# A change to a kernel

A Trainium2 kernel in raw Bass. Each change is traced through the code before it is run; then its result is given, and at the end why.

## The inputs

From the reference program:

~~~python
D_MODEL = 2048
BATCH = 1
SEQ = 256
DEPTH = 1
MEM_LEN = 256
MIX_W = D_MODEL
LRU_W = MIX_W // 4
LRU_BLOCKS = 4
LRU_CONV = 4
LRU_C = 8.0
ML_W = 3 * MIX_W // 8
ML_HEADS = 4
ML_DH = ML_W // ML_HEADS
ML_QKV_BLOCK = 4
ML_CONV = 4
ML_CHUNK = 128
MO_W = MIX_W - LRU_W - ML_W
MO_HEADS = 6
MO_DH = MO_W // MO_HEADS
MOBA_BLOCK = 256
MOBA_TOPK = 3
MOBA_Q_CHUNK = 16
XA_HEADS = 4
XA_DH = 128
XA_W = XA_HEADS * XA_DH
RMS_EPS = 1e-6
LN_EPS = 1e-5
NEG_INF = -1e30
SPLIT_SIZES = (LRU_W, LRU_W, ML_W, ML_W, ML_W, ML_HEADS, ML_HEADS, MO_W, MO_W, MO_W, MO_W)
IN_COLS = sum(SPLIT_SIZES)
SPLIT_POINTS = tuple(int(v) for v in np.cumsum(SPLIT_SIZES)[:-1])
DEPTH_2 = 2
GRID_W = 64
CTX_LEN = 256
N_MIXERS = 2
N_POOL_LAYERS = (DEPTH_2 + N_MIXERS - 1) // N_MIXERS
N_MLA_LAYERS = DEPTH_2 // N_MIXERS
POOL_WIDTH = D_MODEL
POOL_GROUPS = 4
POOL_GROUP_DIM = POOL_WIDTH // POOL_GROUPS
POOL_WINDOWS = (2, 4, 8, 16)
MLA_HEADS = 16
Q_LORA_RANK = 512
KV_LORA_RANK = 512
Q_BLOCK = 128
def setup_inputs(seed=0):
    out = dict(first_inputs(seed))
    for name, value in second_inputs(seed + 1).items():
        if name != "x":
            out[name + "_2"] = value
    return out
def setup_inputs(seed=0):
    import zlib
    import numpy as np
    out = dict(_drawn_inputs(seed))
    spreads = {}
    factors = {'mix_norm_g': 2.87,
     'lru_ba': 8.0,
     'lru_bx': 8.0,
     'ml_conv_b': 5.031,
     'ml_bi': 64.0,
     'ml_norm_g': 7.864,
     'xa_norm_g': 8.0,
     'mem_norm_g': 8.0,
     'ada_b_2': 3.274,
     'pool_b_grp_2': 8.0,
     'mla_q_norm_2': 3.429}
    for name, (base, spread) in spreads.items():
        noise = np.random.default_rng([zlib.crc32(name.encode()), seed]).standard_normal(out[name].shape)
        drawn = base * np.exp(spread * noise) if base else spread * noise
        out[name] = jnp.asarray(drawn.astype(out[name].dtype))
    for name, factor in factors.items():
        out[name] = (out[name] * factor).astype(out[name].dtype)
    return out
~~~

## The kernel

This version passes the check below. Parts that the changes do not touch are left out, as marked.

~~~python
from contextlib import ExitStack
import numpy as np
import concourse.bass as bass
from concourse import mybir
F32 = mybir.dt.float32
F32R = mybir.dt.float32r
ACT = mybir.ActivationFunctionType
ALU = mybir.AluOpType
AX = mybir.AxisListType
P = 128
T = 256
D = 2048
KD = D // P
GW = 512
KC = 4
RMS_EPS = 1e-6
LN_EPS = 1e-5
NEG = -1e30
# ... lines 19 to 25 stand in the diff
        self.tiles = tiles
        self.seqs = seqs
        self.kind = kind
        self.stride = stride
        self.width = width or tiles * P
        self.pack = pack
        self.half = half
# ... lines 33 to 58 stand in the diff
    m = lambda ap: ap.rearrange("j (k p) -> (j k) p", p=P)
    return [
        ("mem_g", v(a["mem_norm_g"][0]), 16), ("mix_g", v(a["mix_norm_g"][0]), 16),
# ... lines 62 to 73 left out
LX, LZ, U, O, Z, G = 40, 44, 48, 54, 60, 66
XAK, XAV = 32, 36
MQ, MK, MV, MZ = 40, 46, 52, 58
CT0 = 16
YT0 = 32
# ... lines 79 to 82 left out
class Steps:
    def __init__(self, sem, order):
        self.sem, self.order, self.done = sem, {key: n + 1 for n, key in enumerate(order)}, 0
        self.chain = None
    def inc(self, ins, *key):
        self.done += 1
        assert self.order[key] == self.done, (key, self.order[key], self.done)
        ins.then_inc(self.sem, 1)
        if self.chain:
            self.chain.wait_ge(self.sem, self.done)
    def wait(self, eng, *key):
        eng.wait_ge(self.sem, self.order[key])
def build(nc, a, out):
    w_in, w_out = a["w_in"][0], a["w_out"][0]
    wq, wkv, wo = a["xa_wq"][0], a["xa_wkv"][0], a["xa_wo"][0]
    pw_in, pw_out = a["pool_w_in_2"][0], a["pool_w_out_2"][0]
    mw_in, mw_out, mw_uq, mw_ukv = a["mla_w_in_2"][0], a["mla_w_out_2"][0], a["mla_w_uq_2"][0], a["mla_w_ukv_2"][0]
    kv = Product("kv", wkv, 4, 2, 4, 1, "copy1", half=1, dest=XAK)
    win_a = Product("win_a", w_in, 4, 6, 4, 1, "copy1", dest=LX)
    win_b = Product("win_b", w_in, 4, 1, 3, 1, "copy1", dest=LX + 24, col0=6 * GW)
    win_c = Product("win_c", w_in, 4, 6, 4, 1, "copy1", dest=MQ, col0=3336)
    mixo = Product("mixo", w_out, 4, 4, 4, 1, "add1", half=1, dest=0)
    xq = Product("xq", wq, 4, 1, 4, 1, "copy1", dest=40)
# ... lines 106 to 132 stand in the diff
        p.unit0 = unit
        unit += p.ada * p.chunks * p.groups
    assert unit == 4 * 48
    ctx = ExitStack()
    with ctx:
        def sb(name, shape, dt=F32):
            return ctx.enter_context(nc.sbuf_tensor(name, shape, dt))
        def sem(name):
            return ctx.enter_context(nc.semaphore(name))
        all_steps = []
        def steps(name, order):
            st = Steps(sem(name), order)
            all_steps.append((name, st))
            return st
        BIG = sb("big", [P, NB, T])
        XS = sb("operand", [P, KD, 2, 2 * T], F32R)
        PS = sb("operand_small", [P, KC, 2, 2 * T], F32R)
        RAW = sb("raw", [P, 2, KC, GW])
        HI = sb("w_high", [P, 2, KC, GW], F32R)
        LO = sb("w_low", [P, 2, KC, GW], F32R)
# ... lines 153 to 157 left out
        V, place, at = {}, {}, 0
        for name, _, n in VEC:
# ... lines 160 to 172 left out
        small = sb("small", [P, 64])
        EPS = small[:, 60:61]
        EPSLN = small[:, 61:62]
        PB = [ctx.enter_context(nc.psum_tensor(f"bank{i}", [P, 512], F32)) for i in range(8)]
        raw_ready = [sem("raw_ready0"), sem("raw_ready1")]
        hi_ready, lo_ready, chunk_done, tile_done = sem("hi_ready"), sem("lo_ready"), sem("chunk_done"), sem("tile_done")
        half_moved, dve_freed, act_freed = sem("half_moved"), sem("bank_freed_dve"), sem("bank_freed_act")
        gate_ready, resid = sem("gate_ready"), sem("residual_step")
        ada_loaded = [sem("ada_loaded0"), sem("ada_loaded1")]
        ada_summed, ada_moved = sem("ada_summed"), sem("ada_moved")
        ada_link = sem("ada_link")
        freed = {"dve": dve_freed, "act": act_freed}
        consts_in, vec_in, tok_in, tok_free = sem("consts_in"), sem("vec_in"), [sem(f"tok_in{n}") for n in range(4)], sem("tok_free")
        setup_done, silu_c = sem("setup_done"), sem("silu_c")
        tr_done, tr_free = sem("transposed"), sem("transpose_moved")
        sq_ready, sq_used, std_ready = sem("squares_ready"), sem("squares_summed"), sem("std_ready")
        hf_ready, xh_ready, xs_ready, norm_link = sem("normed"), sem("operand_high"), sem("operand_ready"), sem("norm_link")
        norm_done, out_done = sem("norm_done"), sem("out_done")
        dch, ach = sem("dve_chain"), sem("act_chain")
        S = {}
        def named(*names):
            for n in names:
                S[n] = sem(n)
        tiles = lambda t0, n=1: BIG[:, t0:t0 + n, :]
        tile = lambda t: BIG[:, t, :]
        block = ctx.enter_context(nc.Block())
        def sp_chunk(sp, p, i, j):
            c, w = p.chunk0 + j, p.chunks * i
            if isinstance(i, int):
                c, w = c + w, 0
# ... lines 203 to 209 stand in the diff
            u0 = p.unit0 + p.ada * j + q
            uw = p.ada * p.chunks * i
            if isinstance(i, int):
                u0, uw = u0 + uw, 0
            part, us = u0 % 4, u0 % 2
# ... lines 215 to 221 stand in the diff
        def sp_group(sp, p, i):
            for j in range(p.chunks):
                sp_chunk(sp, p, i, j)
                for q in range(p.ada):
# ... lines 226 to 241 left out
        def act_high(act, p, i, j):
            c, w = p.chunk0 + j, p.chunks * i
            if isinstance(i, int):
                c, w = c + w, 0
            slot = c % 2
            act.wait_ge(raw_ready[slot], 16 * (c // 2 + 1) + 8 * w)
            if c >= 2 or not isinstance(i, int):
                act.wait_ge(chunk_done, c + w - 1)
            for view in packed(p):
                ins = nc.scalar.activation(view(HI, slot, False), view(RAW, slot, True), ACT.Copy)
            ins.then_inc(hi_ready, 1)
        def dve_low(dve, p, i, j):
            c, w = p.chunk0 + j, p.chunks * i
            if isinstance(i, int):
                c, w = c + w, 0
            slot = c % 2
            dve.wait_ge(hi_ready, c + w + 1)
            for view in packed(p):
                ins = nc.vector.tensor_sub(view(LO, slot, False), view(RAW, slot, True), view(HI, slot, False).bitcast(F32))
            ins.then_inc(lo_ready, 1)
        def wait_tile(eng, p, i, n):
            if n < p.tiles - 1:
                eng.wait_ge(tile_done, p.tile0 + n + 1 + (p.tiles - 1) * i)
            else:
                eng.wait_ge(chunk_done, p.chunk0 + p.chunks + p.chunks * i)
        def dest_ap(p, i, n):
            if isinstance(p.dest, list):
                if p.seqs == 1:
                    return tile(p.dest[n])
                return BIG[:, p.dest[n]:p.dest[n] + 2, :].rearrange("p a t -> p (a t)")
            if isinstance(p.dest, tuple):
                where, t0 = p.dest
                if where == "pool_u":
                    return UPAD[:, n]
                if where == "kr":
                    return KRT[:, :]
                base = YT0 + 2 * (t0 + n)
                if isinstance(i, int):
                    base += 2 * p.tiles * i
                    return BIG[:, base:base + 2, :].rearrange("p a t -> p (a t)")
                return BIG[:, bass.ds(base + 2 * p.tiles * i, 2), :].rearrange("p a t -> p (a t)")
            base = p.dest + n
            if isinstance(i, int):
                return BIG[:, base + p.tiles * i, :]
            return BIG[:, bass.ds(base + p.tiles * i, 1), :].rearrange("p a t -> p (a t)")
        def act_evac(act, p, i, only=None):
# ... lines 288 to 326 stand in the diff
                if isinstance(i, int):
                    u0, uw = u0 + uw, 0
                part, us = u0 % 4, u0 % 2
                dve.wait_ge(ada_loaded[us], 16 * (u0 // 2 + 1) + 8 * uw)
                if part == 0 and (u0 >= 4 or not isinstance(i, int)):
                    dve.wait_ge(ada_summed, u0 // 4 + (0 if isinstance(i, int) else (p.ada * p.chunks // 4) * i))
                for k in range(KC):
                    for v in range(2):
                        if part == 0 and k == 0:
                            ins = nc.vector.tensor_scalar(ACC[:, v], ARAW[:, us, k], SC[:, v, 0:1], None, ALU.mult)
                        else:
                            dve.wait_ge(ada_link, 8 * u0 + 2 * k + v - 1 + 8 * uw)
                            ins = nc.vector.scalar_tensor_tensor(ACC[:, v], ARAW[:, us, k],
                                                                 SC[:, v, part * KC + k:part * KC + k + 1], ACC[:, v],
                                                                 ALU.mult, ALU.add)
                        ins.then_inc(ada_link, 1)
# ... lines 343 to 351 left out
        def act_ada(act, b, w=0, bank=4):
            act.wait_ge(ada_summed, b + 1 + w)
            nc.scalar.activation(AD[:, bass.ds(4 * b + 4 * w, 4)], PB[bank][:, 0:4], ACT.Copy).then_inc(ada_moved, 1)
        def ada_ready(p, i, j):
            done = p.ada * (j + (p.chunks * i if isinstance(i, int) else 0))
            if not p.ada or done % 4 or (done == 0 and isinstance(i, int)):
                return None
            return (p.unit0 + done) // 4 - 1
        def pe_chunk(pe, p, i, j, only=None):
            c, w = p.chunk0 + j, p.chunks * i
            if isinstance(i, int):
                c, w = c + w, 0
            slot = c % 2
# ... lines 365 to 398 stand in the diff
                half += p.tiles * p.groups
            elif p.kind == "add1":
# ... lines 401 to 408 stand in the diff
                for g in range(1, p.groups):
                    sp_group(sp, p, g)
        PRIMED = {"in_mem": [kv], "in_x": [win_a], "mfinish": [win_c], "moba": [mixo], "norm_xa": [xq], "cross": [xo],
                  "pre0": [pu[3]], "pre1": [ckv], "latent0": [uq[0]], "pairs": [mo]}
        for ps in PRIMED.values():
# ... lines 414 to 418 left out
        def unprimed(p, i, j):
            return not isinstance(i, int) or p.chunks * i + j >= p.primed
        def act_product(act, p, former=None, last=True, extra=None):
# ... lines 422 to 443 left out
        def dve_product(dve, p, former=None, last=True, extra=None):
# ... lines 445 to 459 left out
        def pe_product(pe, p, ready=None):
# ... lines 461 to 498 left out
        def src_tiles(n, k, count=1):
            t0, st = n["src"]
# ... lines 501 to 589 left out
        for index, n in enumerate(norms.values()):
# ... lines 591 to 637 left out
        ends = {"pe": sem("stage_end_pe"), "act": sem("stage_end_act"), "dve": sem("stage_end_dve")}
# ... lines 639 to 647 left out
        def dve_log1p(dve, st, y, t, z, z2, out_):
# ... lines 649 to 659 left out
            for c in (15, 13, 11, 9, 7, 5, 3):
                st.wait(dve, last)
                last = f"h{c}"
# ... lines 663 to 734 left out
        def act_lru(act):
# ... lines 736 to 748 left out
            for b in range(4):
                lru_act.wait(act, "q", b)
                lru_act.inc(s(ra(b), ra(b), ACT.Exp, scale=-1.0), "a", b)
            for b in range(4):
                lru_dve.wait(act, "q2", b)
# ... lines 754 to 760 stand in the diff
            n0 += n
        def act_split(act, name, k, src, dst):
            nc.scalar.activation(dst, src, ACT.Copy).then_inc(split_hi, 1)
        def dve_split(dve, name, k, src, dst, hi):
            dve.wait_ge(split_hi, splits[name] + k + 1)
            nc.vector.tensor_sub(dst, src, hi.bitcast(F32)).then_inc(split_lo, 1)
        def rows(t):
# ... lines 768 to 772 left out
        fg_in, sel_in, lw_in = sem("forget_rows_in"), sem("sel_in"), sem("lru_w_in")
# ... lines 774 to 1021 left out
                act_split(act, "ml", i, tile(Z + i), XS[:, 4 + i, 0, T:2 * T])
# ... lines 1023 to 1032 left out
                dve_split(dve, "ml", i, tile(Z + i), XS[:, 4 + i, 1, T:2 * T], XS[:, 4 + i, 0, T:2 * T])
# ... lines 1034 to 1066 left out
        xa_att = Attn("cross", 4, 40, XAK, XAV, False, 44, False)
# ... lines 1068 to 1102 left out
        def act_attn(act, A):
# ... lines 1104 to 1127 left out
        def dve_attn(dve, A):
# ... lines 1129 to 1165 left out
                dve_split(dve, "mo" if A.gates else "xo", h, tile(A.outs + h), XS[:, off + h, 1, T:2 * T],
                          XS[:, off + h, 0, T:2 * T])
        ADV = AD[:, :].rearrange("p (f v) -> p f v", v=2)
        md = sem("modulation_step")
        mdc = [0]
        def dve_mods(dve, l):
            v = nc.vector
            for w in range(2):
                v.tensor_tensor(MODS[:, 2 + w, :], ADV[:, 48 * l:48 * l + 16, w], V[f"ada_b{l}"][:, 0:16], ALU.add).then_inc(md, 1)
                v.tensor_tensor(MODS[:, w, :], ADV[:, 48 * l + 16:48 * l + 32, w], V[f"ada_b{l}"][:, 16:32], ALU.add).then_inc(md, 1)
                mdc[0] += 2
                dve.wait_ge(md, mdc[0])
                v.scalar_tensor_tensor(MODS[:, w, :], MODS[:, w, :], 1.0, V[f"pre{l}"], ALU.add, ALU.mult).then_inc(md, 1)
                mdc[0] += 1
        def dve_gates(dve, l):
            v = nc.vector
            for w in range(2):
                v.tensor_tensor(MODS[:, 4 + w, :], ADV[:, 48 * l + 32:48 * l + 48, w], V[f"ada_b{l}"][:, 32:48], ALU.add).then_inc(md, 1)
                mdc[0] += 1
                dve.wait_ge(md, mdc[0])
                v.tensor_tensor(MODS[:, 4 + w, :], MODS[:, 4 + w, :], V[f"post{l}"], ALU.mult).then_inc(md, 1)
                mdc[0] += 1
        flat = BIG[:, :, :].rearrange("p a t -> p (a t)")
# ... lines 1189 to 1272 stand in the diff
        RTMP = tile(62)
        KRT = BIG[:, 76:78, :].rearrange("p a t -> p (a t)")
        rope_in = sem("rope_in")
# ... lines 1276 to 1280 left out
        def order(first, early, late):
# ... lines 1282 to 1318 left out
        before = lambda j, u, n: divmod(4 * j + u - n, 4)
        def pe_pairs(pe):
            def scores(a, u):
                h, qt = u // 2, u % 2
                bank, r = PB[5 + u % 2], slice(64 * h, 64 * h + 64)
# ... lines 1324 to 1350 left out
            for j in range(10):
                products_on, a = j < 8, j - 1
                att = 0 <= a < 8
                def product(p, n):
                    if products_on:
                        if p is ukv and n == 3 and j:
                            pe.wait_ge(ada_moved, 40 + j)
                        pe_chunk(pe, p[j], 0, 0, only=n)
# ... lines 1359 to 1533 left out
        def pe_out(pe):
            last = norms["post1"]
# ... lines 1536 to 1546 left out
        def act_out(act):
            act_norm(act, norms["post1"])
            for n in range(8):
                k4, h = n // 2, n % 2
                act.wait_ge(out_t, n + 1)
                nc.scalar.activation(OUTT[:, h, 512 * k4:512 * (k4 + 1)], PB[5 + n % 2][:, :], ACT.Copy).then_inc(out_c, 1)
# ... lines 1553 to 1559 left out
        STAGES = ["in_mem", "kv", "in_x", "win_ab", "lru", "mgates", "mproj", "mheads", "mfinish", "win_c", "moba", "mixo",
                  "norm_xa", "xq", "cross", "xo", "final", "pre0", "pools",
                  "post0", "pre1", "latents", "latnorm",
# ... lines 1563 to 1569 stand in the diff
                if DEBUG_STOP == name:
                    name = "dump"
                if loads:
# ... lines 1573 to 1593 left out
        def _(sp):
# ... lines 1595 to 1602 left out
            for p in products[3:]:
# ... lines 1604 to 1608 left out
                if p is uq[0]:
                    sp_pairs(sp)
                    continue
# ... lines 1612 to 1622 stand in the diff
                if name.endswith("_act"):
                    st.chain = act
            def in_mem(act):
# ... lines 1626 to 1634 left out
            def final(act):
                act_norm(act, norms["final"])
                act_turn(act, 2)
            def pre0(act):
                prime(act, "pre0", act_high)
                act_norm(act, norms["pre0"], norms["pre0c"])
            def lru(act):
# ... lines 1642 to 1644 left out
                    act_split(act, "lru", b, tile(LX + b), XS[:, b, 0, T:2 * T])
            def loads(name):
# ... lines 1647 to 1650 left out
                    act.dma_start(LW[:, 4:8], a["lru_wx"][0].rearrange("g i o -> i g o")).then_inc(lw_in, 16)
                if name == "win_c":
# ... lines 1653 to 1658 stand in the diff
                    act.dma_start(ROT, a["rot"]).then_inc(rope_in, 16)
# ... lines 1660 to 1666 stand in the diff
        @block.vector
        def _(dve):
# ... lines 1669 to 1678 left out
            def pre0(dve):
# ... lines 1680 to 1683 left out
            def post0(dve):
# ... lines 1685 to 1687 left out
            def pre1(dve):
# ... lines 1689 to 1694 left out
            def lru(dve):
                dve_lru(dve)
                for b in range(4):
                    dve_split(dve, "lru", b, tile(LX + b), XS[:, b, 1, T:2 * T], XS[:, b, 0, T:2 * T])
# ... lines 1699 to 1705 stand in the diff
        def _(pe):
            def turn_norm(q, *names):
                def go(pe):
                    if q is not None:
                        pe_turn(pe, q)
                    for n in names:
                        pe_norm(pe, norms[n])
                return go
# ... lines 1714 to 1718 left out
            def final(pe):
                pe_norm(pe, norms["final"])
                pe.wait_ge(std_ready, norms["final"]["index"] + 1)
                pe_turn(pe, 2)
            def lru(pe):
                pe.wait_ge(lw_in, 32)
                pe_lru(pe)
# ... lines 1726 to 1732 stand in the diff
def constants():
    p = np.arange(P)
    t = np.arange(T)
    dist = t[None, :] - t[:, None]
    freqs = 10000.0 ** (-np.arange(16, dtype=np.float32) / np.float32(16))
    pos = np.stack([t // 64, t % 64]).astype(np.float32)
    axis, part, f = (p % 64) // 32, (p % 32) // 16, p % 16
    ang = pos[axis, :] * freqs[f].astype(np.float32)[:, None]
# ... lines 1741 to 1750 stand in the diff
        "mlmask": np.where(p[:, None] <= p[None, :], 0.0, NEG).astype(np.float32),
# ... lines 1752 to 1758 stand in the diff
    from concourse.bass_utils import run_bass_kernel_spmd
    nc = bacc.Bacc("TRN2", target_bir_lowering=False, num_devices=1, dynamic_dma_scratch_size=1024)
# ... lines 1761 to 1769 left out
~~~

## The check

Each version is built for the chip and then run in the instruction-level simulator with its race detector on. The run must end, and the outputs must be finite and agree with the reference within bounds. A version can fail by a data race, a semaphore race, a deadlock, NaN or inf, wrong values, a read of memory that it has not written, or a refusal by the build. The simulator fills memory that was never written with NaN and refuses most reads of bytes that still belong to an earlier tile. The race detector takes semaphore waits and drains, with what follows from them, as order. Queue order serves between TensorE's matmuls and transposes, except in the row-tile case below; on another engine it does not order a compute instruction's write after an earlier compute instruction's read, whatever the distance. It also counts as data races, when nothing orders them, two engines on one PSUM bank and 32-partition quadrant, reads included; two matmuls from different row tiles of one tiling mode into one bank and quadrant; and two Pool instructions in which different Q7 cores both read or both write the same 16 partitions, the cores being counted from each operand's start partition. A wait on an engine's compute instruction covers its earlier compute instructions. Most reads of SBUF or PSUM bytes last written under another tensor's name are refused, padding included.

## Change 1, to the kernel above

~~~diff
--- before.py
+++ after.py
@@ -19,7 +19,7 @@
 DEBUG_STOP = None
 class Product:
     def __init__(self, name, w, chunks, groups, tiles, seqs, kind, k_groups=1, stride=GW, width=None, pack=None,
-                 half=0, src="xs", dest=None, col0=0):
+                 half=0, src="xs", dest=None, col0=0, korder=None, banks=8):
         self.name, self.w = name, w
         self.chunks = chunks
         self.groups = groups
@@ -33,26 +33,28 @@
         self.src = src
         self.dest = dest
         self.col0 = col0
+        self.korder = korder or list(range(chunks))
+        self.banks = banks
         self.primed = 0
+RING = [0, 1, 2, 3, 5, 6, 7]
 def plan(steps):
-    chunk = tile = 0
-    dve_free = act_free = 0
-    bank_last = [None] * 4
+    chunk = tile = turn = 0
+    count = {"dve": 0, "act": 0}
+    last = {}
     for p in steps:
         p.chunk0, p.tile0 = chunk, tile
-        p.first_bank_wait = list(bank_last)
-        p.freed = "act" if p.kind == "copy2" else "dve"
-        p.free0 = act_free if p.freed == "act" else dve_free
+        p.freed = "act" if p.kind in ("copy2", "grp") else "dve"
+        p.free0 = count[p.freed]
         chunk += p.chunks * p.groups
         tile += (p.tiles - 1) * p.groups
-        if p.freed == "act":
-            act_free += p.tiles * p.groups
-            end, which = act_free, "act"
-        else:
-            dve_free += p.tiles * p.groups
-            end, which = dve_free, "dve"
-        for n in range(p.tiles):
-            bank_last[n] = (which, end - p.tiles + n + 1)
+        p.bank, p.bank_wait = {}, {}
+        for i in range(p.groups):
+            for n in range(p.tiles):
+                bank = RING[turn % 7] if p.banks == 8 else n
+                turn += 1
+                count[p.freed] += 1
+                p.bank[i, n], p.bank_wait[i, n] = bank, last.get(bank)
+                last[bank] = (p.freed, count[p.freed])
     return chunk
 def vectors(a):
     v = lambda ap: ap.rearrange("(k p) -> k p", p=P)
@@ -106,27 +108,27 @@
     xo = Product("xo", wo, 1, 4, 4, 1, "add1", half=1, dest=0)
     pu = [Product(f"pu{g}", pw_in, 4, 1, 4, 2, "copy2", dest=("pool_u", g), col0=g * GW) for g in range(4)]
     pg = [Product(f"pg{g}", a["pool_w_grp_2"][0][g], 1, 1, 4, 2, "grp", src="ps", dest=("y", 4 * g)) for g in range(4)]
-    pgate = Product("pgate", pw_in, 4, 4, 4, 2, "gate2", dest=("y", 0), col0=D)
-    po = Product("po", pw_out, 4, 4, 4, 2, "copy2", dest=("y", 0))
+    pgate = [Product(f"pgate{g}", pw_in, 4, 1, 4, 2, "gate2", dest=("y", 4 * g), col0=D + g * GW) for g in range(4)]
+    po = Product("po", pw_out, 4, 4, 4, 2, "copy2", src="mixed", dest=("y", 0), korder=[3, 2, 1, 0])
     ckv = Product("ckv", mw_in, 4, 1, 4, 2, "copy2", dest=("y", 0), col0=GW)
     kr = Product("kr", mw_in, 4, 1, 1, 2, "copy2", dest=("kr", 0), col0=2 * GW, width=64, pack="twice")
     cq = Product("cq", mw_in, 4, 1, 4, 1, "copy1", dest=40)
     mg = Product("mg", mw_in, 4, 4, 4, 1, "copy1", dest=16, col0=1088)
     Q_SETS = [[44, 45, 46], [71, 72, 73]]
     KV_SETS = [[32, 34, 36, 38], [40, 67, 42, 69]]
-    uq = [Product(f"uq{j}", mw_uq, 1, 1, 3, 1, "copy1", half=1, width=384, pack="heads", col0=384 * j, dest=Q_SETS[j % 2])
+    uq = [Product(f"uq{j}", mw_uq, 1, 1, 3, 1, "copy1", half=1, width=384, pack="heads", col0=384 * j, dest=Q_SETS[j % 2], banks=4)
           for j in range(8)]
-    ukv = [Product(f"ukv{j}", mw_ukv, 1, 1, 4, 2, "copy2", src="ps", col0=GW * j, dest=KV_SETS[j % 2]) for j in range(8)]
+    ukv = [Product(f"ukv{j}", mw_ukv, 1, 1, 4, 2, "copy2", src="ps", col0=GW * j, dest=KV_SETS[j % 2], banks=4) for j in range(8)]
     mo = Product("mo", mw_out, 4, 4, 4, 1, "copy1", dest=32)
-    POOLS = [3, 2, 1, 0]
-    pool_chain = [pu[3], pu[2], pg[3], pu[1], pg[2], pu[0], pg[1], pg[0], pgate, po]
+    pool_chain = [pu[3], pu[2], pg[3], pu[1], pg[2], pu[0], pg[1], pgate[3], pg[0], pgate[2], pgate[1], pgate[0], po]
     products = [kv, win_a, win_b, win_c, mixo, xq, xo] + pool_chain + [ckv, kr, cq, mg]
     for j in range(8):
         products += [uq[j], ukv[j]]
     products += [mo]
     plan(products)
-    ada = {win_a: 1, win_c: 1, mixo: 1, pgate: 2, po: 2}
-    ada.update({p: 2 for p in pu + uq + ukv})
+    ada = {kv: 1, win_a: 1, win_c: 1, mixo: 1, xq: 1, xo: 1, po: 2}
+    ada.update({p: 1 for p in pu})
+    ada.update({p: 2 for p in pgate + uq + ukv})
     unit = 0
     for p in products:
         p.ada = ada.get(p, 0)
@@ -203,7 +205,7 @@
             slot = c % 2
             if c >= 2 or not isinstance(i, int):
                 sp.wait_ge(lo_ready, c + w - 1)
-            rows = p.w[j * KC * P:(j + 1) * KC * P, :]
+            rows = p.w[p.korder[j] * KC * P:(p.korder[j] + 1) * KC * P, :]
             src = rows.rearrange("(k p) n -> p k n", p=P)[:, :, bass.ds(p.col0 + p.stride * i, p.width)]
             sp.dma_start(RAW[:, slot, :, 0:p.width], src).then_inc(raw_ready[slot], 16)
         def sp_unit(sp, p, i, j, q):
@@ -215,7 +217,7 @@
             if u0 >= 2 or not isinstance(i, int):
                 sp.wait_ge(ada_link, 8 * (u0 + uw - 1))
             b = u0 // 4
-            layer, col = b // 24, (b % 24) * 256 + 64 * uw
+            layer, col = b // 24, (b % 24) * 256
             src = a["ada_w_2"][layer, part * KC * P:(part + 1) * KC * P, :]
             src = src.rearrange("(k p) n -> p k n", p=P)[:, :, bass.ds(col, 256)]
             sp.dma_start(ARAW[:, us], src).then_inc(ada_loaded[us], 16)
@@ -288,39 +290,41 @@
             for n in range(p.tiles) if only is None else [only]:
                 if p.kind == "copy1":
                     wait_tile(act, p, i, n)
-                    nc.scalar.activation(dest_ap(p, i, n), PB[n][:, T:2 * T], ACT.Copy).then_inc(half_moved, 1)
+                    nc.scalar.activation(dest_ap(p, i, n), PB[p.bank[i, n]][:, T:2 * T], ACT.Copy).then_inc(half_moved, 1)
                 elif p.kind == "copy2":
                     wait_tile(act, p, i, n)
-                    src = PB[n][:, :]
+                    src = PB[p.bank[i, n]][:, :]
                     d = dest_ap(p, i, n)
                     if p.dest[0] == "pool_u":
+                        if p.dest[1] < 3:
+                            act.wait_ge(split_lo, splits[f"pp{p.dest[1] + 1}"] + n + 1)
                         src = src.rearrange("p (s t) -> p s t", s=2)
                         d = d[:, :, 8:8 + T]
                     nc.scalar.activation(d, src, ACT.Copy).then_inc(act_freed, 1)
+                elif p.kind == "grp":
+                    wait_tile(act, p, i, n)
+                    k = p.dest[1] + n
+                    nc.scalar.activation(dest_ap(p, i, n), PB[p.bank[i, n]][:, :], ACT.Identity,
+                                         bias=PBS[:, k:k + 1], scale=V["pool_s"][:, k:k + 1]).then_inc(act_freed, 1)
                 elif p.kind == "gate2":
                     wait_tile(act, p, i, n)
-                    nc.scalar.activation(GT[:, n], PB[n][:, :], ACT.Sigmoid).then_inc(gate_ready, 1)
+                    nc.scalar.activation(GT(p, n), PB[p.bank[i, n]][:, :], ACT.Sigmoid).then_inc(gate_ready, 1)
         def dve_evac(dve, p, i, only=None):
             for n in range(p.tiles) if only is None else [only]:
                 d = dest_ap(p, i, n)
                 if p.kind == "copy1":
                     dve.wait_ge(half_moved, p.half0 + n + 1 + p.tiles * i)
-                    nc.vector.tensor_tensor(d, PB[n][:, 0:T], d, ALU.add).then_inc(dve_freed, 1)
+                    nc.vector.tensor_tensor(d, PB[p.bank[i, n]][:, 0:T], d, ALU.add).then_inc(dve_freed, 1)
                 elif p.kind == "add1":
                     wait_tile(dve, p, i, n)
-                    nc.vector.tensor_tensor(d, PB[n][:, T:2 * T], d, ALU.add).then_inc(resid, 1)
+                    nc.vector.tensor_tensor(d, PB[p.bank[i, n]][:, T:2 * T], d, ALU.add).then_inc(resid, 1)
                     dve.wait_ge(resid, p.half0 + n + 1 + p.tiles * i)
-                    nc.vector.tensor_tensor(d, PB[n][:, 0:T], d, ALU.add).then_inc(dve_freed, 1)
-                elif p.kind == "grp":
-                    wait_tile(dve, p, i, n)
-                    k = p.dest[1] + n
-                    nc.vector.tensor_scalar(d, PB[n][:, :], V["pool_b"][:, k:k + 1], V["pool_s"][:, k:k + 1],
-                                            ALU.add, ALU.mult).then_inc(dve_freed, 1)
+                    nc.vector.tensor_tensor(d, PB[p.bank[i, n]][:, 0:T], d, ALU.add).then_inc(dve_freed, 1)
                 elif p.kind == "gate2":
-                    dve.wait_ge(gate_ready, n + 1 + p.tiles * i)
-                    nc.vector.tensor_tensor(GT[:, n], GT[:, n], PB[n][:, :], ALU.mult).then_inc(dve_freed, 1)
-                    dve.wait_ge(dve_freed, p.free0 + n + 1 + p.tiles * i)
-                    nc.vector.tensor_tensor(d, GT[:, n], d, ALU.mult).then_inc(resid, 1)
+                    dve.wait_ge(gate_ready, p.gate0 + n + 1)
+                    nc.vector.tensor_tensor(GT(p, n), GT(p, n), PB[p.bank[i, n]][:, :], ALU.mult).then_inc(dve_freed, 1)
+                    dve.wait_ge(dve_freed, p.free0 + n + 1)
+                    nc.vector.tensor_tensor(d, GT(p, n), d, ALU.mult).then_inc(resid, 1)
         def dve_ada(dve, p, i, j, only=None):
             for q in range(p.ada) if only is None else [only]:
                 u0, uw = p.unit0 + p.ada * j + q, p.ada * p.chunks * i
@@ -365,34 +369,33 @@
             if only in (None, 0):
                 pe.wait_ge(lo_ready, c + w + 1)
             for n in range(p.tiles) if only is None else [only]:
-                if j == 0:
-                    if isinstance(i, int) and i == 0:
-                        if p.first_bank_wait[n]:
-                            pe.wait_ge(freed[p.first_bank_wait[n][0]], p.first_bank_wait[n][1])
-                    else:
-                        pe.wait_ge(freed[p.freed], p.free0 + p.tiles * i - p.tiles + n + 1)
+                if j == 0 and p.bank_wait[i, n]:
+                    pe.wait_ge(freed[p.bank_wait[i, n][0]], p.bank_wait[i, n][1])
+                bank = PB[p.bank[i, n]]
                 for k in range(KC):
-                    kk = j * KC + k
+                    kk = p.korder[j] * KC + k
                     pick = lambda buf: buf[:, slot, k, n * P:(n + 1) * P]
-                    first, last = kk == 0, kk == p.chunks * KC - 1
+                    first, last = j == 0 and k == 0, j == p.chunks - 1 and k == KC - 1
                     if p.seqs == 1:
                         x = XS[:, kk, :, p.half * T:(p.half + 1) * T]
-                        pe.matmul(PB[n][:, :], pick(HI), x, start=first, stop=False, skip_group_check=True)
-                        ins = pe.matmul(PB[n][:, T:2 * T], pick(LO), x[:, 0, :], start=False, stop=last,
+                        pe.matmul(bank[:, :], pick(HI), x, start=first, stop=False, skip_group_check=True)
+                        ins = pe.matmul(bank[:, T:2 * T], pick(LO), x[:, 0, :], start=False, stop=last,
                                         skip_group_check=True)
                     else:
-                        x = (XS if p.src == "xs" else PS)[:, kk]
-                        pe.matmul(PB[n][:, :], pick(HI), x[:, 0, :], start=first, stop=False, skip_group_check=True)
-                        pe.matmul(PB[n][:, :], pick(HI), x[:, 1, :], start=False, stop=False, skip_group_check=True)
-                        ins = pe.matmul(PB[n][:, :], pick(LO), x[:, 0, :], start=False, stop=last,
+                        if p.src == "mixed":
+                            x = PS[:, kk - 12] if kk >= 12 else XS[:, kk]
+                        else:
+                            x = (XS if p.src == "xs" else PS)[:, kk]
+                        pe.matmul(bank[:, :], pick(HI), x[:, 0, :], start=first, stop=False, skip_group_check=True)
+                        pe.matmul(bank[:, :], pick(HI), x[:, 1, :], start=False, stop=False, skip_group_check=True)
+                        ins = pe.matmul(bank[:, :], pick(LO), x[:, 0, :], start=False, stop=last,
                                         skip_group_check=True)
                 if n < p.tiles - 1:
                     if j == p.chunks - 1:
                         ins.then_inc(tile_done, 1)
                 else:
                     ins.then_inc(chunk_done, 1)
-        half = 0
-        rs = 0
+        half = rs = gates = 0
         for p in products:
             if p.kind == "copy1":
                 p.half0 = half
@@ -401,8 +404,9 @@
                 p.half0 = rs
                 rs += p.tiles * p.groups
             elif p.kind == "gate2":
-                p.steps0 = rs
+                p.steps0, p.gate0 = rs, gates
                 rs += p.tiles * p.groups
+                gates += p.tiles
         def sp_product(sp, p):
             sp_group(sp, p, 0)
             if p.groups > 1:
@@ -754,7 +758,7 @@
                 lru_act.inc(s(lq(b), lq(b), ACT.Sqrt), "sq", b)
         split_hi, split_lo = sem("split_high"), sem("split_low")
         splits = {}
-        order = [("lru", 4), ("ml", 6), ("mo", 6), ("xo", 4), ("pp3", 4), ("pp2", 4), ("pp1", 4), ("pp0", 4), ("py", 16)]
+        order = [("lru", 4), ("ml", 6), ("mo", 6), ("xo", 4), ("pp3", 4), ("pp2", 4), ("pp1", 4), ("pp0", 4), ("py3", 4), ("py2", 4), ("py1", 4), ("py0", 4)]
         n0 = 0
         for name, n in order:
             splits[name] = n0
@@ -1189,84 +1193,168 @@
         PADW = T + 16
         UPAD = flat[:, 64 * T:64 * T + 4 * 2 * PADW].rearrange("p (n s t) -> p n s t", n=4, s=2)
         p0 = 64 * T + 8 * PADW
-        INV = flat[:, p0:p0 + T]
-        TA = [flat[:, p0 + T + m * 2 * PADW:p0 + T + (m + 1) * 2 * PADW].rearrange("p (s t) -> p s t", s=2) for m in range(2)]
-        GT = BIG[:, 64:72, :].rearrange("p (n a) t -> p n (a t)", a=2)
-        inv_in, pooled, pool_link, pads = sem("inverse_counts_in"), sem("pooled"), sem("pool_link"), sem("pads_clear")
-        plc = [0]
-        def gp_pool(gp, g):
-            w = 2 ** (g + 1)
-            left = w // 2
-            turn = POOLS.index(g)
-            if turn == 0:
-                gp.wait_ge(ends["dve"], POOL_STAGE)
-                gp.wait_ge(ends["act"], POOL_STAGE)
-                gp.wait_ge(ends["pe"], POOL_STAGE)
-                nc.gpsimd.memset(UPAD[:, :, :, 0:8], 0.0).then_inc(pads, 1)
-                nc.gpsimd.memset(UPAD[:, :, :, 8 + T:PADW], 0.0).then_inc(pads, 1)
-                gp.wait_ge(pads, 2)
-            else:
-                gp.wait_ge(pooled, 4 * turn)
-            gp.dma_start(INV, a["inv_counts"][g:g + 1, :].to_broadcast([P, T])).then_inc(inv_in, 16)
-            gp.wait_ge(inv_in, 16 * (turn + 1))
-            def link(ins):
-                plc[0] += 1
-                ins.then_inc(pool_link, 1)
-                gp.wait_ge(pool_link, plc[0])
+        TA = [flat[:, p0 + m * 2 * PADW:p0 + (m + 1) * 2 * PADW].rearrange("p (s t) -> p s t", s=2) for m in range(2)]
+        EDGE = flat[:, p0 + 4 * PADW:p0 + 4 * PADW + 64].rearrange("p (g e) -> p g e", g=4)
+        PBS = small[:, 0:16]
+        edges_in = sem("edge_factors_in")
+        def GT(p, n):
+            t0 = 32 if p is pgate[3] else 64
+            return BIG[:, t0 + 2 * n:t0 + 2 * n + 2, :].rearrange("p a t -> p (a t)")
+        def pool_names(g):
+            return [f"a{d}" for d in range(g + 1)] + ["el"] + (["er"] if g else []) + ["p"]
+        pool_dve = steps("pool_dve", [("pad0",), ("pad1",), ("bs",)]
+                         + [(n, g, t) for g in (3, 2, 1, 0) for t in range(4) for n in pool_names(g)])
+        def dve_pool_setup(dve):
+            pool_dve.inc(nc.vector.memset(UPAD[:, :, :, 0:8], 0.0), "pad0")
+            pool_dve.inc(nc.vector.memset(UPAD[:, :, :, 8 + T:PADW], 0.0), "pad1")
+            pool_dve.inc(nc.vector.tensor_tensor(PBS, V["pool_b"], V["pool_s"], ALU.mult), "bs")
+        def dve_pool(dve, g, n):
+            v, st = nc.vector, pool_dve
+            w, left = 2 ** (g + 1), 2 ** g
+            dve.wait_ge(act_freed, pu[g].free0 + n + 1)
+            if (g, n) == (3, 0):
+                st.wait(dve, "pad1")
+                dve.wait_ge(edges_in, 16)
+            src, width = UPAD[:, n], PADW
+            for d in range(g + 1):
+                if d:
+                    st.wait(dve, f"a{d - 1}", g, n)
+                width -= 2 ** d
+                st.inc(v.tensor_tensor(TA[d % 2][:, :, 0:width], src[:, :, 0:width], src[:, :, 2 ** d:2 ** d + width], ALU.add),
+                       f"a{d}", g, n)
+                src = TA[d % 2]
+            st.wait(dve, f"a{g}", g, n)
+            mean = src[:, :, 8 - left:8 - left + T]
+            st.inc(v.tensor_tensor(mean[:, :, 0:left], mean[:, :, 0:left],
+                                   EDGE[:, g, 0:left].unsqueeze(1).to_broadcast([P, 2, left]), ALU.mult), "el", g, n)
+            last = "el"
+            if g:
+                right = left - 1
+                st.inc(v.tensor_tensor(mean[:, :, T - right:T], mean[:, :, T - right:T],
+                                       EDGE[:, g, 16 - right:16].unsqueeze(1).to_broadcast([P, 2, right]), ALU.mult), "er", g, n)
+                last = "er"
+            st.wait(dve, last, g, n)
+            u = UPAD[:, n, :, 8:8 + T]
+            st.inc(v.scalar_tensor_tensor(u, mean, 1.0 / w, u, ALU.mult, ALU.subtract), "p", g, n)
+        def pooled_ap(n, part):
+            return PS[:, n, part, :].rearrange("p (s t) -> p s t", s=2)
+        def act_pooled(act, g, n):
+            pool_dve.wait(act, "p", g, n)
+            if g < 3:
+                act.wait_ge(chunk_done, pg[g + 1].chunk0 + 1)
+            act_split(act, None, n, UPAD[:, n, :, 8:8 + T], pooled_ap(n, 0))
+        def dve_pooled(dve, g, n):
+            dve_split(dve, f"pp{g}", n, UPAD[:, n, :, 8:8 + T], pooled_ap(n, 1), pooled_ap(n, 0))
+        def gated_ap(k, part):
+            return PS[:, k - 12, part, :] if k >= 12 else XS[:, k, part, :]
+        def y_of(k):
+            return BIG[:, YT0 + 2 * k:YT0 + 2 * k + 2, :].rearrange("p a t -> p (a t)")
+        def act_gated(act, q):
+            last = pg[0] if q == 3 else pgate[0]
+            act.wait_ge(chunk_done, last.chunk0 + last.chunks)
             for n in range(4):
-                gp.wait_ge(act_freed, pu[g].free0 + n + 1)
-                src, width, span = UPAD[:, n], PADW, 1
-                m = 0
-                while span < w:
-                    width -= span
-                    link(nc.gpsimd.tensor_tensor(TA[m][:, :, 0:width], src[:, :, 0:width], src[:, :, span:span + width], ALU.add))
-                    src, m, span = TA[m], 1 - m, 2 * span
-                link(nc.gpsimd.tensor_tensor(TA[m][:, :, 0:T], src[:, :, 8 - left:8 - left + T],
-                                             INV.unsqueeze(1).to_broadcast([P, 2, T]), ALU.mult))
-                u = UPAD[:, n, :, 8:8 + T]
-                nc.gpsimd.tensor_tensor(u, TA[m][:, :, 0:T], u, ALU.subtract).then_inc(pooled, 1)
-                gp.wait_ge(pooled, 4 * turn + n + 1)
-        gate_steps = pgate.steps0
-        def pooled_split(eng, me, g, former):
-            if former is not None:
-                eng.wait_ge(chunk_done, pg[former].chunk0 + 1)
+                act.wait_ge(resid, pgate[q].steps0 + n + 1)
+                act_split(act, None, n, y_of(4 * q + n), gated_ap(4 * q + n, 0))
+        def dve_gated(dve, q):
             for n in range(4):
-                u = UPAD[:, n, :, 8:8 + T]
-                s2 = lambda part: PS[:, n, part, :].rearrange("p (s t) -> p s t", s=2)
-                eng.wait_ge(pooled, 4 * POOLS.index(g) + n + 1)
-                if me == "act":
-                    act_split(eng, f"pp{g}", n, u, s2(0))
-                else:
-                    dve_split(eng, f"pp{g}", n, u, s2(1), s2(0))
-            if me == "act":
-                eng.wait_ge(split_lo, splits[f"pp{g}"] + 4)
-        def gated_split(eng, me, j):
-            if j == 0:
-                eng.wait_ge(chunk_done, pgate.chunk0 + 16)
-            for k in range(4 * j, 4 * j + 4):
-                y = BIG[:, YT0 + 2 * k:YT0 + 2 * k + 2, :].rearrange("p a t -> p (a t)")
-                if me == "act":
-                    eng.wait_ge(resid, gate_steps + k + 1)
-                    act_split(eng, "py", k, y, XS[:, k, 0, :])
-                else:
-                    dve_split(eng, "py", k, y, XS[:, k, 1, :], XS[:, k, 0, :])
-        def run_pool_chain(eng, me, product):
-            for n, p in enumerate(pool_chain):
-                extra = None
-                if p in pg:
-                    g = pg.index(p)
-                    turn = POOLS.index(g)
-                    extra = lambda e, j, g=g, turn=turn: pooled_split(e, me, g, POOLS[turn - 1] if turn else None)
-                if p is po:
-                    extra = lambda e, j: gated_split(e, me, j)
-                product(eng, p, former=pool_chain[n - 1] if n else None, last=p is po, extra=extra)
-        def pe_pool_chain(pe):
+                dve_split(dve, f"py{q}", n, y_of(4 * q + n), gated_ap(4 * q + n, 1), gated_ap(4 * q + n, 0))
+        def act_pools(act):
+            former = None
+            for p in pool_chain[:-1]:
+                for j in range(p.chunks):
+                    if unprimed(p, 0, j):
+                        act_high(act, p, 0, j)
+                    if j == 0 and former is not None:
+                        act_evac(act, former, 0)
+                    b = ada_ready(p, 0, j)
+                    if b is not None:
+                        act_ada(act, b)
+                    if p is pu[2]:
+                        act_pooled(act, 3, j)
+                    if p is pu[1]:
+                        act_pooled(act, 2, j)
+                    if p is pu[0]:
+                        act_pooled(act, 1, j)
+                    if p is pgate[3]:
+                        act_pooled(act, 0, j)
+                    if p is pgate[2] and j == 1:
+                        act_gated(act, 3)
+                if p.ada:
+                    act_ada(act, (p.unit0 + p.ada * p.chunks) // 4 - 1)
+                former = p
+            for i in range(po.groups):
+                for j in range(po.chunks):
+                    act_high(act, po, i, j)
+                    if i == 0 and j == 0:
+                        act_gated(act, 2)
+                        act_evac(act, former, 0)
+                    elif i == 0 and j == 1:
+                        act_gated(act, 1)
+                    elif i == 0 and j == 2:
+                        act_gated(act, 0)
+                    elif j == 0:
+                        act_evac(act, po, i - 1)
+                    b = ada_ready(po, i, j)
+                    if b is not None:
+                        act_ada(act, b)
+            act_evac(act, po, po.groups - 1)
+            act_ada(act, (po.unit0 + po.ada * po.chunks * po.groups) // 4 - 1)
+        def dve_pools(dve):
+            dve_pool_setup(dve)
+            former = None
+            for p in pool_chain[:-1]:
+                for j in range(p.chunks):
+                    if unprimed(p, 0, j):
+                        dve_low(dve, p, 0, j)
+                    if j == 0 and former is not None:
+                        dve_evac(dve, former, 0)
+                    if p is pu[2]:
+                        dve_pool(dve, 3, j)
+                    if p is pg[3]:
+                        dve_pool(dve, 2, 0)
+                    if p is pg[2]:
+                        dve_pool(dve, 1, 0)
+                    if p is pg[1]:
+                        dve_pool(dve, 0, 0)
+                    if j < 3:
+                        if p is pu[1]:
+                            dve_pool(dve, 2, j + 1)
+                        if p is pu[0]:
+                            dve_pool(dve, 1, j + 1)
+                        if p is pgate[3]:
+                            dve_pool(dve, 0, j + 1)
+                    dve_ada(dve, p, 0, j)
+                    if p is pu[2]:
+                        dve_pooled(dve, 3, j)
+                    if p is pu[1]:
+                        dve_pooled(dve, 2, j)
+                    if p is pu[0]:
+                        dve_pooled(dve, 1, j)
+                    if p is pgate[3]:
+                        dve_pooled(dve, 0, j)
+                    if p is pgate[2] and j == 1:
+                        dve_gated(dve, 3)
+                former = p
+            for i in range(po.groups):
+                for j in range(po.chunks):
+                    if (i, j) != (0, 1):
+                        dve_low(dve, po, i, j)
+                    if i == 0 and j == 0:
+                        dve_gated(dve, 2)
+                        dve_low(dve, po, 0, 1)
+                        dve_evac(dve, former, 0)
+                    elif i == 0 and j == 1:
+                        dve_gated(dve, 1)
+                    elif i == 0 and j == 2:
+                        dve_gated(dve, 0)
+                    dve_ada(dve, po, i, j)
+        def pe_pools(pe):
             for p in pool_chain:
                 ready = None
                 if p in pg:
                     ready = lambda e, j, g=pg.index(p): e.wait_ge(split_lo, splits[f"pp{g}"] + 4)
                 if p is po:
-                    ready = lambda e, j: e.wait_ge(split_lo, splits["py"] + 4 * j + 4)
+                    ready = lambda e, j: e.wait_ge(split_lo, splits[f"py{po.korder[j]}"] + 4)
                 pe_product(pe, p, ready)
         COS, SIN = tile(60), tile(61)
         ROT = BIG[:, 64, 0:P]
@@ -1563,7 +1651,6 @@
                   "latent0", "pairs"] + [] + ["mo", "out"]
         CHAINS = {"win_ab": [win_a, win_b], "latents": [ckv, kr, cq, mg]}
         stage_of = {p.name: name for name, chain in CHAINS.items() for p in chain}
-        POOL_STAGE = STAGES.index("pre0") + 1
         by_name = {p.name: p for p in products}
         def run(eng, me, stage_fn, product_fn, split=None, loads=None):
             for name in STAGES:
@@ -1612,11 +1699,6 @@
                 sp_product(sp, p)
             if not DEBUG_STOP:
                 sp_out(sp)
-        @block.gpsimd
-        def _(gp):
-            if not DEBUG_STOP or STAGES.index(DEBUG_STOP) > STAGES.index("pools"):
-                for g in POOLS:
-                    gp_pool(gp, g)
         @block.scalar
         def _(act):
             for name, st in all_steps:
@@ -1653,6 +1735,8 @@
                     act.dma_start(DIST, a["dist"].rearrange("(q p) k -> p q k", p=P)).then_inc(dist_in, 16)
                 if name == "xo":
                     sp_turn(act, 2, a["ctx_2"][0])
+                if name == "pools":
+                    act.dma_start(EDGE, a["pool_edges"].to_broadcast([P, 4, 16])).then_inc(edges_in, 16)
                 if name == "latent0":
                     act.dma_start(COS, a["cos"]).then_inc(rope_in, 16)
                     act.dma_start(SIN, a["sin"]).then_inc(rope_in, 16)
@@ -1660,7 +1744,7 @@
             both = lambda *names: (lambda act: act_norm(act, *[norms[n] for n in names]))
             stages_ = dict(in_mem=in_mem, in_x=in_x, lru=lru, mgates=act_mgates, mproj=act_mproj, mheads=act_mheads,
                            mfinish=act_mfinish, moba=lambda e: act_attn(e, mo_att), norm_xa=both("xa"),
-                           cross=lambda e: act_attn(e, xa_att), final=final, pre0=pre0, pools=lambda e: run_pool_chain(e, "act", act_product),
+                           cross=lambda e: act_attn(e, xa_att), final=final, pre0=pre0, pools=act_pools,
                            post0=both("post0", "post0c"), pre1=both("pre1", "pre1c"), latnorm=both("ckv", "ckvc", "cq"),
                            latent0=act_latent0, pairs=act_pairs, out=act_out)
             run(act, "act", stages_, act_product, act_high, loads)
@@ -1699,7 +1783,7 @@
             both = lambda *names: (lambda dve: [dve_norm(dve, norms[n]) for n in names])
             stages_ = dict(in_mem=in_mem, in_x=in_x, lru=lru, mgates=dve_mgates, mproj=dve_mproj, mheads=dve_mheads,
                            mfinish=dve_mfinish, moba=lambda e: dve_attn(e, mo_att), norm_xa=both("xa"),
-                           cross=lambda e: dve_attn(e, xa_att), final=both("final"), pre0=pre0, pools=lambda e: run_pool_chain(e, "dve", dve_product),
+                           cross=lambda e: dve_attn(e, xa_att), final=both("final"), pre0=pre0, pools=dve_pools,
                            post0=post0, pre1=pre1, latnorm=lambda e: [dve_norm(e, norms[n]) for n in ("ckv", "ckvc", "cq")], latent0=dve_latent0, pairs=dve_pairs, out=post1)
             run(dve, "dve", stages_, dve_product, dve_low)
         @block.tensor
@@ -1726,7 +1810,7 @@
             stages_ = dict(in_mem=in_mem, in_x=turn_norm(1, "mix"), lru=lru, mgates=pe_mgates, mproj=pe_mproj, mheads=pe_mheads,
                            mfinish=pe_mfinish, moba=lambda e: pe_attn(e, mo_att), norm_xa=turn_norm(None, "xa"),
                            cross=lambda e: pe_attn(e, xa_att), final=final, pre0=turn_norm(None, "pre0", "pre0c"),
-                           pools=pe_pool_chain, post0=turn_norm(None, "post0", "post0c"), pre1=turn_norm(None, "pre1", "pre1c"),
+                           pools=pe_pools, post0=turn_norm(None, "post0", "post0c"), pre1=turn_norm(None, "pre1", "pre1c"),
                            latnorm=turn_norm(None, "ckv", "ckvc", "cq"), latent0=pe_latent0, pairs=pe_pairs,
                            out=pe_out)
             run(pe, "pe", stages_, pe_product)
@@ -1741,10 +1825,11 @@
     rot = np.zeros((P, P), np.float32)
     partner = np.where(part == 0, p + 16, p - 16)
     rot[partner, p] = np.where(part == 0, -1.0, 1.0)
-    counts = []
+    edges = []
     for w in (2, 4, 8, 16):
         left = w // 2
-        counts.append(np.minimum(t + w - left, T) - np.maximum(t - left, 0))
+        counts = np.minimum(t + w - left, T) - np.maximum(t - left, 0)
+        edges.append((w / counts)[np.r_[0:8, T - 8:T]])
     return {
         "ident": np.eye(P, dtype=np.float32),
         "blockmask": (p[:, None] // 4 == p[None, :] // 4).astype(np.float32),
@@ -1752,7 +1837,7 @@
         "sel": np.kron(np.eye(4, dtype=np.float32), np.ones((1, P), np.float32)),
         "dist": np.where(dist <= 0, dist, -1e33).astype(np.float32),
         "cos": np.cos(ang).astype(np.float32), "sin": np.sin(ang).astype(np.float32), "rot": rot,
-        "inv_counts": (1.0 / np.stack(counts)).astype(np.float32),
+        "pool_edges": np.stack(edges)[None].astype(np.float32),
     }
 def kernel(**inputs):
     import concourse.bacc as bacc
~~~

### Trace

1. Hunks in order.
 - `Product`: adds `korder` and `banks`.
 - `plan`: a ring of seven banks (0-3, 5-7), with `bank` and `bank_wait` per (group, tile); "grp" frees on act.
 - Products: `pgate` split in four, `po` with `src="mixed"` and `korder=[3,2,1,0]`, a new `pool_chain`, new ada counts.
 - `sp_chunk` and `sp_unit`: row order and column.
 - `act_evac`, `dve_evac`: bank lookup; grp moves to ScalarE; gates use `gate0`.
 - `pe_chunk`: bank waits, start flags, mixed operand.
 - Splits: `py3..py0`.
 - Pool code: GpSimd removed, replaced by VectorE steps `pool_dve`, with TA, EDGE, PBS and GT buffers.
 - Stage tables, the EDGE load, and the constants.

2. Ada total. kv 4·2=8, win_a 24, win_c 24, mixo 16, xq 4, xo 1·4=4: 80. pu 4·4·1=16: 96. pgate 4·4·2=32: 128. po 4·4·2=32: 160. uq 8·2 and ukv 8·2=32: 192. `assert unit == 4 * 48` holds. Layer 0 needs 24 blocks = 96 units, done by the end of pu. In pool-chain order, pu3, pu2, pu1, pu0 give 80..95, then pgate3 starts at 96. Layer 0 modulations are needed at pre0 (columns 0-31, units below 64: blocks 0-15), and 80 units are done before pre0. Gates for post0 need blocks 16-23, of which 20-23 are done in the pools.

3. `col = (b % 24) * 256` drops `64 * uw`. When i is an int, `uw` becomes 0, so the dropped term is zero. All printed loops pass ints (`for g in range(1, p.groups)`), and `p.bank[i, n]` also needs ints. Harmless.

4. Who handles ada for kv, xq and xo? `act_product`, `dve_product` and the PE's part are left out; they call generic helpers keyed on `p.ada`, as `sp_group` does. SC must be ready at kv: `silu_c` is made in setup, in lines left out. For kv, `ada_ready(p,0,j)`: done 0 gives None; j=1..3 gives done%4≠0. For i=1, j=0: done=4, block 0. The end gives block 1. The product functions must emit the final block; that is hidden. `act_ada` uses `bank=4`, which RING omits, so bank 4 stays for ada.

5. Ring banks against users outside products: does any stage (norms, attention, turns) use banks 5-7 while the ring does? Norm sums and attention run in separate stages. `pe_chunk` waits for `bank_wait`, covering only product evacuations. A product starting after a norm would write bank 5 that the norm's readers used. Stage ends `ends` exist, and the norm outputs must be ready before a product's operands are, so norm PSUM reads precede. During pools no norm runs. For attention, operand splits follow the outputs, which follow PSUM reads. For pairs, banks=4 keeps uq and ukv on 0-3, while PB[5+u%2] serve attention. The deferred direction, norms writing banks whose product is not yet evacuated, has its waits in lines left out; a residual norm depends on evacuated data.

6. Ring versus wait counts. `wait_tile` uses tile_done and chunk_done in PE order; plan counts follow product order per freeing engine. act_freed increments: copy2 and grp, in evacuation order pu3, pu2, pg3, pu1, pg2, pu0, pg1, pg0, po: `act_pools` evacuates `former` in chain order. gate2 frees on dve: pgate3, 2, 1, 0 in chain order. Does this count `dve_freed` exactly? The second gate operation increments `resid`, so yes. `p.gate0`: 0, 4, 8, 12, matching `gate_ready`.

7. Could the deferred evacuation stall? Take pu3's four tiles, then pu2 with three further banks. pu2 tile 3 at j=0 waits for the first pu3 bank, freed when act, in pu2 j=0, does `act_high` then `act_evac(former)`. PE has pu2 chunk 0 HI/LO before that: `dve_low` for pu2 j=0 comes first. For pg3 (one chunk): act does `act_high(pg3)`, which waits `chunk_done, c-1` (the chunk two back, done), then evacuates pu2. But `act_evac` of pu2 writes UPAD, waiting on `split_lo` for pp3 n, produced by `dve_pooled(3, j)` in pu2's chunks. Good. pg3 on PE needs pp3 all four. For pu2 j=3, dve does `dve_pool(3,3)`, ada, `dve_pooled(3,3)`, which waits `split_hi` from `act_pooled(3,3)`. act waits "p". No cycle.

8. pg3 on dve: `dve_low` then `dve_pool(2,0)`, waiting `act_freed` for pu2 tile 0. act evacuates pu2 in pg3's slot. Next pu1 j=0: act does `act_high`, `act_evac(pg3)`, then `act_pooled(2,0)`, waiting for "p" and `chunk_done` of pg3. Consistent. pg2: act evacuates pu1, which waits pp2 splits, done in pu1's slots. pg1 evacuates pu0, waiting pp1 splits in pu0's slots. pgate3 j: pooled 0. Then pg0 evacuates pgate3's gate.

9. `pool_dve` order: (n, g, t) for g 3,2,1,0, t 0..3, names a0..ag, el, er, p. For g=0: a0, el, p. Issue order: 3,0..3; 2,0; 2,1..3; and so on. `j<3` gives j+1 = 1..3. The order assert holds.

10. Same-engine VectorE hazards: TA reuse. The next tile's a0 writes TA[0], which was read by the prior tile's last steps. The race detector does not order a later write after an earlier read by queue. For g=3: a0→TA0, a1→TA1 (reads TA0), a2→TA0 (reads TA1; waits a1, which covers a1's read of TA0). a3→TA1 reads TA0 and waits a2. Then `mean`=TA1, and "p" reads TA1. The next tile's a0 writes TA0, last read by a3; "el" waited for a3, so it is covered. Next a1 writes TA1, read by the previous p: a1 waits a0 (new), and "a wait on an engine's compute instruction covers its earlier compute instructions", p included. For g=2: a0 TA0, a1 TA1, a2 TA0, p reads TA0. The next tile's a0 writes TA0, which p reads: is there a wait on p between them? For (2,0)→(2,1): between lie pg3's ada (none) and pu1's `dve_low` and `dve_evac(pg3)` (grp: nothing). At j=0: `dve_pool(2,1)` waits `act_freed, pu2.free0+2`, not p.

11. So test (2,0)→(2,1). dve: (2,0) p in pg3's slot; then `dve_low(pu1,0)` waits `hi_ready`, then `dve_pool(2,1)` waits `act_freed` for pu2 tile 1. act's `hi_ready` for pu1 j=0 comes before `act_pooled(2,0)`, so it does not follow p. The a0 write to TA0 in tile 1 thus has no printed wait above p.

12. (2,1)→(2,2): `dve_ada(pu1, j=0)` lies between, one unit with eight `ada_link` steps; `dve.wait_ge(ada_link, ...)` after p waits on an ada instruction issued after p, which covers earlier ones. `dve_pooled(2,0)` also waits `split_hi`, which follows act's "p" wait for tile 0. So later tiles are covered; only the first pair matters.

13. Does `dve_low(pu1, 0)` or the opening at pg3 supply an order? pg3 has ada 0, and `dve_pooled` is not called for pg3. Would act's wait help? `act_high(pu1,0)` waits `raw_ready` and `chunk_done` of c-1, i.e. pu1's chunk two back, pu2's last chunk. That needs pu2's operands, not p. `raw_ready` for that slot waits `lo_ready` of c-1, dve's low for pu2's last chunk, before p. No cover. g=0 is the same shape: a0 writes TA0 and p reads TA0; (0,0) in pg1's slot, (0,1) in pgate3 j=0 after `dve_low` and `dve_evac(pg1)`, a grp, so nothing.

14. Is p's TA0 read possibly covered by p's own write? The detector takes only waits and drains; p incremented `pool_dve`'s semaphore but nobody on dve waits for it before (2,1)'s a0. `Steps.inc` adds a wait only when `self.chain` is set. The printed act line sets it for names ending "_act": `if name.endswith("_act"): st.chain = act`. `pool_dve` may be chained by the hidden opening of the vector block (lines 1669 to 1678): `Steps(...)` are collected in `all_steps`, and the explicit `st.wait(dve, ...)` lines would be redundant if so. `dve_log1p` likewise calls `st.wait(dve, last)` explicitly, which suggests that dve steps are not chained.

15. The g=3→g=2 edge: (3,3) p reads TA1; (2,0) a0 writes TA0, and ada of pu2 lies between. Covered. Between g=1 tiles: p reads TA1, a1 waits a0, covered. So the parity of g decides: even g exposes the a0 write.

16. Other places, briefly. GT for pgate3 at tiles 32-39, y of pgate3 at 56-63: disjoint; UPAD begins at tile 64, and 64-71 for later GT overlaps UPAD only after pg0's operands are split. `gated_ap` for k≥12 writes PS after `pg[0]`'s chunk; XS after `pgate[0]`. In `pools`, PBS is read by ScalarE after split waits that follow "bs". EDGE load precedes by `edges_in`. TA spans p0+4·272, with EDGE behind it.

17. Weighing. The certain write-after-read is TA0: `a0` of (2,1) over the read by "p" of (2,0), with (0,1) over (0,0) next. VectorE queue order does not cover this in the detector. The only unseen rescue is a chain over lines left out. The forecast is a data race found there.

Verdict before the run: it fails with a data race (chance of passing: 30 in 100).

### Result

The version failed with a data race.

~~~text
RaceCondition: Single-core race (core 0)
WRITE(big) without proper synchronization with prior op READ(big) which is DVE instruction #1709, but this WRITE is only synchronized with DVE instructions through #1707.
Prior Instruction I-7288 : DVE TensorTensor wait:S[bank_freed_dve]>=96 out=[dt.float32@big_set+14336:[[19968, 128], [1, 512]]] in=[dt.float32@big_set+8192:[[19968, 128], [1, 512]], dt.float32@big_set+14336:[[19968, 128], [1, 512]]] op=AluOpType.mult  update:S[residual_step]++1
Current Instruction I-2260 : ACT Activation wait:S[tile_done]>=96 out=[dt.float32@big_set+8192:[[19968, 128], [1, 512]]] in=[dt.float32@bank1_set:[[512, 128], [1, 512]], dt.float32@small_set:[[64, 128], [1, 1]], dt.float32@vectors_set+384:[[512, 128], [1, 1]], 0] func=ActivationFunctionType.Identity  update:S[bank_freed_act]++1
~~~

## Trying a fix

The read, DVE #1709, is the second gate product of `pgate[3]`, tile 0: it takes `GT(p, n)` at `big` offset 8192 (tiles 32-33) and updates y at 14336 (tile 56). The write is `pg[0]`'s "grp" evacuation of bank 1 on ACT. Its destination is `YT0 + 2 * 0`, also tile 32. `GT` places `pgate[3]`'s gates over the y of `pg[0]`, pair by pair. DVE reads them in `pg[0]`'s slot after `dve_low`; `pg[0]` has one chunk, so `tile_done` 96 reaches back only to that low half. A repair that keeps the buffers and the chain must make each `pg[0]` write follow the matching `resid` step, `pgate[3].steps0 + n + 1`. Waiting in the "grp" branch keeps the buffers and the chain. `GT` reuse at tile 64 needs nothing: the next gate product's later chunks follow the former evacuation.

~~~diff
--- before.py
+++ after.py
@@ -304,4 +304,6 @@
                 elif p.kind == "grp":
                     wait_tile(act, p, i, n)
+                    if p is pg[0]:
+                        act.wait_ge(resid, pgate[3].steps0 + n + 1)
                     k = p.dest[1] + n
                     nc.scalar.activation(dest_ap(p, i, n), PB[p.bank[i, n]][:, :], ACT.Identity,
~~~

Each `resid` step completes after the gate tile has been read, so the overlapping ACT write is ordered for all four tiles. No cycle arises: ACT has evacuated `pgate[3]` before this wait, and DVE needs nothing later from ACT to finish that evacuation. The count comes from `steps0`, which `act_gated` uses too. What remains is a second race that this one hid, in `po` or in stages that now meet ring banks 5 to 7; that risk is moderate. Chance of passing: 82 in 100.

The patched version passed the check.

The pass confirms that the missing order was VectorE's gate read before `pg[0]`'s write, and that no second fault showed; the patched version was not run on a chip. The four waits cure the fault and keep the whole change. They hold each `pg[0]` evacuation, and what ACT issues after it, until the gate product that reads the same tiles is done. One wait for `pgate[3].steps0 + 4` before `act_evac` of `pg[0]` would also serve.

## Why change 1 failed

The check takes semaphore waits as order between engines, and a write must come after another engine's last read of the bytes. The Trainium skill's overview page likewise calls unsynchronised concurrent access to the same memory a real hazard. Before the change all gates followed every pg product, and `GT` lay at tiles 64 to 71, clear of y. A chip could multiply `pgate[3]`'s y by `pg[0]`'s output.

The trace in hindsight. The outcome, a data race, was reached by a wrong cause. Steps 10 to 15 and 17 blamed `TA[0]`. Step 15's "even g exposes the a0 write" and step 17's "certain write-after-read is TA0" are false for this check: the message names another pair at a later point of the pools, and the patched version passes with those pool lines unchanged.

Step 14's "suggests that dve steps are not chained" is likely false: the name `pool_dve` fits a `_dve` counterpart of the printed `_act` test, in left-out lines; that step was a guess. Its "nobody on dve waits for it before (2,1)'s a0" would then be false too, since a chained `inc` makes VectorE wait for each step.

Step 16 held one of the two facts needed, "GT for pgate3 at tiles 32-39", and compared it only with that product's own y at 56-63, which is indeed "disjoint"; it never placed the y of `pg[0]`. Its claim about 64-71 stands. Step 5 rested partly on left-out lines; the pass shows no fault there in the simulator.

To carry over. When a change reorders products and gives a temporary new tiles, list every later write over those tiles, and check that each is ordered after the temporary's last read, by a wait that covers that read and not only an earlier step of the reading engine.
